# A change to a kernel

A Trainium2 kernel in Tile. Each change is traced through the code before it is run; then its result is given, and at the end why.

## The inputs

From the reference program:

~~~python
D_MODEL = 1024
BATCH = 1
SEQ = 1024
DEPTH = 2
MIX_WIDTH = D_MODEL
POOL_WIDTH = D_MODEL // 4
SG_WIDTH = D_MODEL // 4
SB_WIDTH = D_MODEL // 2
POOL_WINDOWS = (2, 4, 8, 16)
N_POOL_GROUPS = len(POOL_WINDOWS)
POOL_GW = POOL_WIDTH // N_POOL_GROUPS
CHUNK = 128
SG_HEADS = 4
SG_HD = SG_WIDTH // SG_HEADS
SB_HD = 64
SB_HEADS = SB_WIDTH // SB_HD
Q_BLOCK = 128
IN_COLS = POOL_WIDTH + 2 * SG_WIDTH + 3 * SB_WIDTH
D_FF = 4 * D_MODEL
EPS = 1e-6
kernel_name = "hybrid_pool_sgmlp_stickbreak_block"
_drawn_inputs = setup_inputs
def setup_inputs(seed: int = 0) -> dict:
    key = jax.random.key(seed)
    ks = jax.random.split(key, 16)
    f32 = jnp.float32
    nrm = lambda k, shape, s: jax.random.normal(k, shape, f32) * s
    return {
        "x": jax.random.normal(ks[0], (BATCH, SEQ, D_MODEL), f32),
        "norm1": 1.0 + nrm(ks[1], (DEPTH, D_MODEL), 0.02),
        "w_in": nrm(ks[2], (DEPTH, D_MODEL, IN_COLS), D_MODEL ** -0.5),
        "pool_w": nrm(ks[3], (DEPTH, N_POOL_GROUPS, POOL_GW, POOL_GW), POOL_GW ** -0.5),
        "pool_scale": 1.0 + nrm(ks[4], (DEPTH, POOL_WIDTH), 0.02),
        "sg_norm": 1.0 + nrm(ks[5], (DEPTH, SG_WIDTH), 0.02),
        "sg_w": nrm(ks[6], (DEPTH, SG_HEADS, CHUNK, CHUNK), 0.5 * CHUNK ** -0.5),
        "sg_b": 1.0 + nrm(ks[7], (DEPTH, SG_HEADS, CHUNK), 0.1),
        "w_out": nrm(ks[8], (DEPTH, MIX_WIDTH, D_MODEL), MIX_WIDTH ** -0.5),
        "norm2": 1.0 + nrm(ks[9], (DEPTH, D_MODEL), 0.02),
        "w_up": nrm(ks[10], (DEPTH, D_MODEL, D_FF), D_MODEL ** -0.5),
        "w_down": nrm(ks[11], (DEPTH, D_FF, D_MODEL), 0.5 * D_FF ** -0.5),
        "final_norm": 1.0 + nrm(ks[12], (D_MODEL,), 0.02),
    }
def setup_inputs(seed=0):
    import zlib
    import numpy as np
    out = dict(_drawn_inputs(seed))
    spreads = {}
    factors = {'norm1': 3.154, 'pool_scale': 6.15, 'sg_norm': 8.0, 'norm2': 4.087, 'final_norm': 2.892}
    for name, (base, spread) in spreads.items():
        noise = np.random.default_rng([zlib.crc32(name.encode()), seed]).standard_normal(out[name].shape)
        drawn = base * np.exp(spread * noise) if base else spread * noise
        out[name] = __import__('jax').numpy.asarray(drawn.astype(out[name].dtype))
    for name, factor in factors.items():
        out[name] = (out[name] * factor).astype(out[name].dtype)
    return out
~~~

## The kernel

This version passes the check below. Parts that the changes do not touch are left out, as marked.

~~~python
import concourse.bass as bass
import concourse.tile as tile
from concourse import mybir
from concourse.masks import make_identity
F32 = mybir.dt.float32
F32R = mybir.dt.float32r
AF = mybir.ActivationFunctionType
ALU = mybir.AluOpType
PSUM = bass.MemoryType.PSUM
P = 128
S = 1024
D = 1024
KT = D // P
CH = 512
NB = S // P
DEPTH = 2
NFT = 32
GRP = 4
# ... lines 19 to 24 stand in the diff
GELU_A = 0.044715
GELU_B = 1.5957691216057308
ISQ = 0.125
C_N1 = 0
C_N2 = C_N1 + DEPTH * KT
C_NF = C_N2 + DEPTH * KT
C_PS = C_NF + KT
C_IC = C_PS + DEPTH * 2
C_END = C_IC + 2 * PADW
def trunk_kernel(tc, xT, w_in, w_out, w_up, w_down, pool_w, sgw, sgb, sgn, cst, outT):
    nc = tc.nc
    per = tc.alloc_tile_pool(name="per", bufs=1) if False else None
    from contextlib import ExitStack
    with ExitStack() as ctx:
        per = ctx.enter_context(tc.tile_pool(name="per", bufs=1))
        pps = ctx.enter_context(tc.tile_pool(name="pps", bufs=1, space=PSUM))
        ident = per.tile([P, P], F32, name="ident")
        make_identity(nc, ident)
        ones = per.tile([P, 2], F32, name="ones")
        nc.vector.memset(ones, 1.0)
        mhalf = per.tile([P, 4], F32, name="mhalf")
        nc.vector.memset(mhalf, -0.5)
        cs = per.tile([P, C_END], F32, name="cs")
        nc.sync.dma_start(cs, cst)
        uid = [0]
        def nm(s):
            uid[0] += 1
            return f"{s}_{uid[0]}"
        def t512(tag, bufs, dt=F32, pool=None):
            return (pool or per).tile([P, CH], dt, tag=tag, name=nm(tag), bufs=bufs)
        def tmp():
# ... lines 56 to 62 stand in the diff
        xh, xl, rbc, rst = {}, {}, {}, {}
        acc = {}
        def split(hi, lo, src):
            nc.scalar.copy(hi, src)
            nc.vector.tensor_sub(lo, src, hi.bitcast(F32))
        def put_x(k, c, src, gain):
            g = cs[:, gain + k : gain + k + 1]
            h = t512("xh", 16, F32R)
            nc.scalar.activation(h, src, AF.Copy, scale=g)
            lo = t512("xl", 16, F32R)
            nc.vector.scalar_tensor_tensor(
                out=lo, in0=src, scalar=g, in1=h.bitcast(F32), op0=ALU.mult, op1=ALU.subtract
            )
            xh[k, c], xl[k, c] = h, lo
# ... lines 77 to 90 stand in the diff
            for b in range(4):
                for i, a in enumerate(acc[c]):
                    nc.tensor.matmul(
                        ps[:, 2 * b : 2 * b + 2], a[:, b * P : (b + 1) * P], ones, start=i == 0, stop=i == n - 1
                    )
            r = per.tile([P, 4], F32, tag="rst", name=nm("rst"), bufs=4)
            nc.vector.tensor_scalar(
                out=r, in0=ps[:, 0:8].rearrange("p (b two) -> p b two", two=2)[:, :, 0],
                scalar1=1.0 / D, scalar2=EPS, op0=ALU.mult, op1=ALU.add,
            )
            nc.gpsimd.tensor_tensor(out=r, in0=r, in1=mhalf, op=ALU.pow)
            pb = psm()
            for b in range(4):
                nc.tensor.matmul(pb[:, b * P : (b + 1) * P], r[:, b : b + 1].broadcast_to([P, P]), ident, start=True, stop=True)
            bc = t512("rbc", 3)
            nc.scalar.copy(bc, pb)
            rst[c], rbc[c] = r, bc
        def load_w(src, pool=None, tag="w", bufs=2):
            raw = per.tile([P, D], F32, tag="raw", name=nm("raw"), bufs=2)
            nc.sync.dma_start(raw, src)
            pool = pool or per
            h = pool.tile([P, D], F32R, tag=tag + "h", name=nm(tag + "h"), bufs=bufs)
            lo = pool.tile([P, D], F32R, tag=tag + "l", name=nm(tag + "l"), bufs=bufs)
            split(h, lo, raw)
            return h, lo
        def mm3(ps, wx, first, last):
            n = len(wx)
            for i, ((ah, al), (bh, bl)) in enumerate(wx):
                nc.tensor.matmul(ps, ah, bh, start=first and i == 0, stop=False)
                nc.tensor.matmul(ps, ah, bl, start=False, stop=False)
                nc.tensor.matmul(ps, al, bh, start=False, stop=last and i == n - 1)
        def proj(w, c):
            ps = psj()
            mm3(
                ps,
                [((w[0][:, k * P : (k + 1) * P], w[1][:, k * P : (k + 1) * P]), (xh[k, c], xl[k, c])) for k in range(KT)],
# ... lines 127 to 192 stand in the diff
                            sc = rst[c][:, o : o + 1]
                            nc.scalar.activation(t[:, o, :, 0:64], p3, AF.Copy, scale=sc)
                            nc.vector.scalar_tensor_tensor(
# ... lines 196 to 231 stand in the diff
                    prev, res = None, {}
                    for kc in ((0, 1) if c == 0 else (1,)):
                        lo = o * P if kc == c else 0
                        w = CH - lo
                        z = ap.tile([P, CH], F32, tag="z", name=nm("z"), bufs=3)
                        kt = kx[pr, h, kc]
                        nc.tensor.matmul(z[:, 0:w], qh[pr, h, c][:, qs], kt[:, lo:CH], start=True, stop=False)
                        nc.tensor.matmul(z[:, 0:w], ql[pr, c][HI[h], qs], kt[HI[h], lo:CH], start=False, stop=True)
                        s = t512("s", NS, F32, at)
                        a = t512("a", NA, F32, at)
                        nc.scalar.activation(s[:, lo:CH], z[:, 0:w], AF.Sigmoid, scale=-ISQ)
                        nc.scalar.activation(a[:, lo:CH], z[:, 0:w], AF.Sigmoid, scale=ISQ)
                        if prev is None:
                            for t, fill in ((s, 1.0), (a, 0.0)):
                                nc.gpsimd.affine_select(
                                    out=t[:, lo : lo + P], in_=t[:, lo : lo + P], pattern=[[1, P]],
                                    compare_op=ALU.is_gt, fill=fill, base=0, channel_multiplier=-1,
                                )
                        else:
                            nc.gpsimd.tensor_mul(a[:, 0:1], a[:, 0:1], prev[:, CH - 1 : CH])
                        sl = s[:, lo:CH]
                        nc.vector.tensor_tensor_scan(
                            sl, sl, sl, 1.0 if prev is None else prev[:, CH - 1 : CH], ALU.mult, ALU.bypass
                        )
                        eng = MUL[turn[0] % len(MUL)]
                        turn[0] += 1
                        eng.tensor_mul(a[:, lo + 1 : CH], a[:, lo + 1 : CH], s[:, lo : CH - 1])
# ... lines 259 to 318 stand in the diff
                return pop_.tile([P, CH], F32, tag="po", name=nm("po"), bufs=4)
            def psg():
                return pop_.tile([P, CH], F32, tag="pg", name=nm("pg"), bufs=2)
            misc[0] = psg
            yq = tc.tile_pool(name=f"yq{l}", bufs=1, side="right", reuse_waits="tile")
            yq_ = yq.__enter__()
            yh, yl = {}, {}
            def split_y(half):
                for k in range(4):
                    for c in (1, 0):
                        if half == 1:
                            src = yatt[k, c]
                        elif k < 2:
                            src = pa[k][:, c * CH : (c + 1) * CH]
                        else:
                            src = xu[k - 2, c]
                        h, lo = t512("yh", 8, F32R, yq_), t512("yl", 8, F32R, yq_)
                        split(h, lo, src)
# ... lines 337 to 343 stand in the diff
                            ps = pso()
                            mm3(
                                ps,
                                [
                                    (
                                        tuple(t[:, (me * 4 + k) * P : (me * 4 + k + 1) * P] for t in w),
                                        (yh[4 * half + k, c], yl[4 * half + k, c]),
                                    )
                                    for k in range(4)
                                ],
                                True, True,
                            )
                            evac(m, c, ps)
            x1 = {}
            def first(m, c, ps):
                xr = tmp()
                nc.sync.dma_start(xr, xres[l, m, c])
                x1[m, c] = t512("xh", 16)
                nc.vector.tensor_add(x1[m, c], ps, xr)
            with tc.tile_pool(name=f"mx{l}", bufs=1, reuse_waits="tile") as mx:
                def big(dt=F32):
# ... lines 365 to 388 stand in the diff
                        nc.vector.tensor_mul(xu[pr, c], ps, rbc[c])
                pw = tmp()[:, 0:256].rearrange("p (i d) -> p i d", i=2)
                nc.gpsimd.memset(pw, 0.0)
                for g in range(4):
                    r = slice((g % 2) * 64, (g % 2) * 64 + 64)
                    nc.sync.dma_start(pw[r, g // 2, r], pool_w[l, g])
                pwh = mx.tile([P, 2, P], F32R, name="pwh")
                nc.scalar.copy(pwh, pw)
                pwl = mx.tile([P, 2, P], F32R, name="pwl")
                nc.vector.tensor_sub(pwl, pw, pwh.bitcast(F32))
                for i in range(2):
                    a = pa[i]
                    cur, ln, wdw = a, S + PADW, 1
                    sums = {}
                    while wdw < WINDOWS[i][1]:
                        rows = slice(64, 128) if 2 * wdw == WINDOWS[i][1] else slice(0, 128)
                        nx = big()
                        ln -= wdw
                        nc.gpsimd.tensor_add(nx[rows, 0:ln], cur[rows, 0:ln], cur[rows, wdw : wdw + ln])
                        cur = nx
                        wdw *= 2
                        sums[wdw] = cur
                    E0 = S - PADW
                    for e in range(2):
                        rows = slice(64 * e, 64 * e + 64)
                        win = WINDOWS[i][e]
                        sm = sums[win]
                        ic = cs[rows, C_IC + i * PADW : C_IC + (i + 1) * PADW]
                        nc.vector.tensor_mul(sm[rows, E0:S], sm[rows, E0:S], ic)
                        nc.vector.tensor_sub(a[rows, E0:S], sm[rows, E0:S], a[rows, E0:S])
                        nc.vector.scalar_tensor_tensor(
                            out=a[rows, 0:E0], in0=sm[rows, 0:E0], scalar=1.0 / win, in1=a[rows, 0:E0],
                            op0=ALU.mult, op1=ALU.subtract,
                        )
                    dh = big(F32R)
                    nc.scalar.copy(dh[:, 0:S], a[:, 0:S])
                    dl = big(F32R)
                    nc.vector.tensor_sub(dl[:, 0:S], a[:, 0:S], dh[:, 0:S].bitcast(F32))
                    psc = cs[:, C_PS + 2 * l + i : C_PS + 2 * l + i + 1]
                    for c in (1, 0):
                        csl = slice(c * CH, (c + 1) * CH)
                        ps = psg()
                        mm3(ps, [((pwh[:, i, :], pwl[:, i, :]), (dh[:, csl], dl[:, csl]))], True, True)
                        nc.scalar.activation(a[:, csl], ps, AF.Copy, scale=psc)
                sw = tmp().rearrange("p (h t) -> p h t", h=4)
                nc.sync.dma_start(sw, sgw[l])
                nc.gpsimd.affine_select(
                    out=sw, in_=sw, pattern=[[0, 4], [-1, P]], compare_op=ALU.is_ge, fill=0.0,
                    base=0, channel_multiplier=1,
                )
                swh = mx.tile([P, 4, P], F32R, name="swh")
                nc.scalar.copy(swh, sw)
# ... lines 441 to 446 left out
                def gelu(dst, src, t):
                    nc.gpsimd.tensor_mul(t, src, src)
                    nc.gpsimd.tensor_scalar(out=t, in0=t, scalar1=GELU_A, scalar2=1.0, op0=ALU.mult, op1=ALU.add)
                    nc.gpsimd.tensor_mul(t, t, src)
                    nc.scalar.activation(t, t, AF.Sigmoid, scale=GELU_B)
                    nc.vector.tensor_mul(dst, src, t)
                for c in (1, 0):
                    x = xg[c]
                    t = big()[:, 0:S]
                    gelu(x, x, t)
                    ss = mx.tile([P, 4], F32, tag="ss", name=nm("ss"), bufs=2)
                    for o in range(4):
                        nc.scalar.activation(
                            t[:, o * 256 : (o + 1) * 256], x[:, o * 256 : (o + 1) * 256], AF.Square,
                            accum_out=ss[:, o : o + 1],
                        )
                    nc.vector.tensor_scalar(out=ss, in0=ss, scalar1=1.0 / 256, scalar2=EPS, op0=ALU.mult, op1=ALU.add)
                    nc.gpsimd.tensor_tensor(out=ss, in0=ss, in1=mhalf, op=ALU.pow)
                    for o in range(4):
                        sl = slice(o * 256, (o + 1) * 256)
                        nc.vector.scalar_tensor_tensor(
                            out=x[:, sl], in0=x[:, sl], scalar=ss[:, o : o + 1], in1=gn, op0=ALU.mult, op1=ALU.mult
                        )
                    vh = big(F32R)
                    nc.scalar.copy(vh[:, 0:S], x)
                    vl = big(F32R)
                    nc.vector.tensor_sub(vl[:, 0:S], x, vh[:, 0:S].bitcast(F32))
                    for pr in range(2):
                        u = xu[pr, c]
                        gelu(u, u, t512("gt", 3, F32, mx))
                        g = t512("gt", 3, F32, mx)
                        for b2 in range(2):
                            ps = psg()
                            for e in range(2):
                                o = 2 * b2 + e
                                vs = slice(o * 256 + pr * P, o * 256 + pr * P + P)
                                rhs = tuple(
                                    w_[:, 2 * pr : 2 * pr + 2, :].rearrange("p h t -> p (h t)") for w_ in (swh, swl)
                                )
                                mm3(ps[:, 256 * e : 256 * e + 256], [((vh[:, vs], vl[:, vs]), rhs)], True, True)
                            p4 = ps.rearrange("p (b h t) -> p b h t", b=2, h=2)
                            for h in range(2):
                                rows = slice(64 * h, 64 * h + 64)
                                nc.vector.tensor_add(
                                    g[rows, 256 * b2 : 256 * b2 + 256].rearrange("p (b t) -> p b t", b=2),
                                    p4[rows, :, h, :],
                                    sb[rows, pr, :].unsqueeze(1).broadcast_to([64, 2, P]),
                                )
                        nc.gpsimd.tensor_mul(u, u, g)
                split_y(1)
                out_proj(1, first)
            xap = tc.tile_pool(name=f"xa{l}", bufs=1, reuse_waits="tile")
            xap_ = xap.__enter__()
            xa = {}
            def second(m, c, ps):
                xa[m, c] = t512("xa", 16, F32, xap_)
                nc.vector.tensor_add(xa[m, c], ps, x1[m, c])
                put_x(m, c, xa[m, c], C_N2 + l * KT)
                add_sq(m, c, xa[m, c])
            split_y(0)
            out_proj(0, second)
            yq.__exit__(None, None, None)
            yp.__exit__(None, None, None)
            misc[0] = psg
            with tc.tile_pool(name=f"ml{l}", bufs=1, reuse_waits="tile") as ml:
                for c in (1, 0):
                    rms(c)
                for g in range(NFT // GRP):
# ... lines 515 to 521 stand in the diff
                            nc.vector.scalar_tensor_tensor(
                                out=r, in0=ps, scalar=0.0, in1=rbc[c], op0=ALU.max, op1=ALU.mult
                            )
                            h = t512("ah", 8, F32R, ml)
                            nc.scalar.activation(h, r, AF.Square)
                            nc.gpsimd.tensor_mul(r, r, r)
                            lo = t512("al", 8, F32R, ml)
# ... lines 529 to 538 stand in the diff
                            ps,
                            [((wd[f][0][:, msl], wd[f][1][:, msl]), (ah[f, c], al[f, c])) for f in range(GRP)],
                            True, True,
                        )
                        nc.vector.tensor_add(xa[m, c], ps, xa[m, c])
                        if last:
                            if l < DEPTH - 1:
                                put_x(m, c, xa[m, c], C_N1 + (l + 1) * KT)
                                nc.sync.dma_start(xres[l + 1, m, c], xa[m, c])
                            add_sq(m, c, xa[m, c])
                            if l == DEPTH - 1 and m == KT - 1:
                                rms(c)
                                for k in range(KT):
                                    o = tmp()
                                    nc.vector.scalar_tensor_tensor(
                                        out=o, in0=xa[k, c], scalar=cs[:, C_NF + k : C_NF + k + 1], in1=rbc[c],
                                        op0=ALU.mult, op1=ALU.mult,
                                    )
                                    nc.sync.dma_start(outT[k * P : (k + 1) * P, c * CH : (c + 1) * CH], o)
            xap.__exit__(None, None, None)
            pop.__exit__(None, None, None)
def _layout(i):
    import numpy as np
    f = lambda a: np.ascontiguousarray(a)
    x = i["x"]
    w_in = i["w_in"]
    L = w_in.shape[0]
    def mtiles(w):
        r, c = w.shape[1:]
        return w.reshape(L, r // P, P, c // P, P).transpose(0, 3, 2, 1, 4).reshape(L, c // P, P, r)
    def vtiles(w):
        c = w.shape[2]
        return w.reshape(L, 2, 4, P, c // 256, 256).transpose(0, 4, 1, 3, 2, 5).reshape(L, c // 128, P, 1024)
    out = {}
    out["xT"] = f(x[0, ::-1].T)
    out["w_in"] = f(np.concatenate([
        mtiles(w_in[:, :, 768:1280]),
        mtiles(w_in[:, :, 1280:1792]),
        mtiles(w_in[:, :, 0:256]),
        mtiles(w_in[:, :, 256:512]),
        vtiles(w_in[:, :, 1792:2304]),
        vtiles(w_in[:, :, 512:768]),
    ], axis=1))
    wo = i["w_out"].reshape(L, 2, 4, P, 4, 2, P)
    out["w_out"] = f(wo.transpose(0, 1, 4, 3, 5, 2, 6).reshape(L, 8, P, 1024))
    out["w_up"] = f(mtiles(i["w_up"]))
    out["w_down"] = f(i["w_down"].reshape(L, NFT, P, D))
    out["pool_w"] = f(i["pool_w"])
    out["sgw"] = f(i["sg_w"][:, :, ::-1, ::-1].transpose(0, 3, 1, 2))
    sgb = i["sg_b"][:, :, ::-1].reshape(L, 2, 2, 1, P)
    out["sgb"] = f(np.broadcast_to(sgb, (L, 2, 2, 64, P)).transpose(0, 2, 3, 1, 4).reshape(L, P, 2, P))
# ... lines 590 to 600 left out
def kernel(**inputs):
# ... lines 602 to 607 left out
    for name, a in arrs.items():
        arrays[f"in_{name}"] = a
        args.append(nc.dram_tensor(f"in_{name}", a.shape, mybir.dt.from_np(a.dtype), kind="ExternalInput").ap())
    args.append(nc.dram_tensor("out_T", (D, S), F32, kind="ExternalOutput").ap())
# ... lines 612 to 614 left out
    return r.results[0]["out_T"].T[::-1][None].copy()
~~~

## The check

Each version is built for the chip and then run in the instruction-level simulator with its race detector on. The run must end, and the outputs must be finite and agree with the reference within bounds. A version can fail by a data race, a semaphore race, a deadlock, NaN or inf, wrong values, a read of memory that it has not written, or a refusal by the build. The simulator fills memory that was never written with NaN and refuses most reads of bytes that still belong to an earlier tile. Tile gives a tile its slot at its first write; tiles of one tag take their slots in the order in which the code first writes them, while other ready work may be reordered; a deadlock over slots is found when the kernel is built.

## Change 1, to the kernel above

~~~diff
--- before.py
+++ after.py
@@ -19,6 +19,16 @@
 NS = 4
 NA = 7
 NBIG = 4
+BLK = (15, 11, 7, 3)
+def SCHED(fill, spread, vs, p0, v_steps, qk_steps):
+    fill[0] = p0[0:1] + vs[0:4]
+    fill[1] = p0[1:2]
+    fill[2] = vs[4:6]
+    fill[3] = vs[6:8]
+    spread(qk_steps(1), 4, 8)
+    spread(v_steps(1) + qk_steps(2), 8, 16)
+    spread(qk_steps(3), 16, 24)
+MULS = "pv"
 EPS = 1e-6
 WINDOWS = ((2, 4), (8, 16))
 PADW = 16
@@ -56,7 +66,7 @@
             return t512("tmp", 4)
         def psj():
             return pps.tile([P, CH], F32, tag="pj", name=nm("pj"), bufs=2)
-        MUL = (nc.gpsimd, nc.vector)
+        MUL = tuple({"p": nc.gpsimd, "v": nc.vector}[e] for e in MULS)
         misc = [None]
         def psm():
             return misc[0]()
@@ -77,14 +87,17 @@
         def add_sq(k, c, src, two=None):
             if k == 0:
                 acc[c] = []
-            if len(acc[c]) <= int(two is not None):
-                acc[c].append(t512("rbc", 3, F32, two if acc[c] else None))
-                nc.scalar.activation(acc[c][-1], src, AF.Square)
+            new = len(acc[c]) <= int(two is not None)
+            if new:
+                acc[c].append(t512("th", 2, F32, two) if acc[c] else t512("rbc", 3))
+            a = acc[c][k % len(acc[c])]
+            sq = a if new else tmp()
+            if two is None or k % 2:
+                nc.scalar.activation(sq, src, AF.Square)
             else:
-                sq = tmp()
-                nc.scalar.activation(sq, src, AF.Square)
-                a = acc[c][k % len(acc[c])]
-                (nc.vector if two and k % 2 else nc.gpsimd).tensor_add(a, a, sq)
+                nc.gpsimd.tensor_mul(sq, src, src)
+            if not new:
+                (nc.vector if two is not None and k % 2 else nc.gpsimd).tensor_add(a, a, sq)
         def rms(c):
             ps = psm()
             n = len(acc[c])
@@ -127,66 +140,67 @@
                 True, True,
             )
             return ps
-        def proj_tok(w2, c, evac):
-            for o in range(4):
+        def proj_tok(w2, c, o, out):
+            for k in range(KT):
+                xs_ = tuple(t[k, c][:, o * P : (o + 1) * P] for t in (xh, xl))
+                ws_ = tuple(t[:, (k % 4) * 256 : (k % 4 + 1) * 256] for t in w2[k // 4])
+                mm3(out, [(xs_, ws_)], k == 0, k == KT - 1)
+        def tok_steps(w2, start, evac):
+            bank = []
+            def step(c, o):
+                if o == 0:
+                    start(c)
                 if o % 2 == 0:
-                    ps = psj()
-                out = ps[:, (o % 2) * 256 : (o % 2) * 256 + 256]
-                mm3(
-                    out,
-                    [
-                        (
-                            (xh[k, c][:, o * P : (o + 1) * P], xl[k, c][:, o * P : (o + 1) * P]),
-                            tuple(t[:, (k % 4) * 256 : (k % 4 + 1) * 256] for t in w2[k // 4]),
-                        )
-                        for k in range(KT)
-                    ],
-                    True, True,
-                )
-                evac(o, out)
-        misc[0] = psj
+                    bank.append(psj())
+                out = bank[-1][:, (o % 2) * 256 : (o % 2) * 256 + 256]
+                proj_tok(w2, c, o, out)
+                evac(c, o, out)
+            return [lambda c=c, o=o: step(c, o) for c in (1, 0) for o in range(4)]
         xd = ctx.enter_context(tc.tile_pool(name="xd", bufs=1, space=bass.MemoryType.DRAM))
         xres = {}
         for k in range(KT):
             for c in (1, 0):
                 xres[0, k, c] = xT[k * P : (k + 1) * P, c * CH : (c + 1) * CH]
                 xres[1, k, c] = xd.tile([P, CH], F32, tag=f"xd{k}{c}", name=f"xd_{k}_{c}")
-        def load_v(l, hf):
-            return [load_w(w_in[l, 12 + 2 * hf + i]) for i in range(2)]
-        with tc.tile_pool(name="st", bufs=1) as st:
-            xs = {}
-            def load_x(c, ks):
-                for k in ks:
-                    xs[k, c] = st.tile([P, CH], F32, name=nm("xs"))
-                    nc.sync.dma_start(xs[k, c], xres[0, k, c])
-            def use_x(c, ks):
-                for k in ks:
-                    put_x(k, c, xs[k, c], C_N1)
-                    add_sq(k, c, xs[k, c], st)
-            load_x(1, range(2))
-            w2 = load_v(0, 0)
-            load_x(1, range(2, 8))
-            use_x(1, range(8))
-            rms(1)
-            load_x(0, range(8))
-            use_x(0, range(8))
+        order = []
+        for l in range(DEPTH):
+            order += [w_in[l, i] for i in (4, 0, 12, 13, 5, 1, 14, 15, 6, 2, 7, 3, 8, 9, 16, 17, 10, 11)]
+            order += [w_out[l, i] for i in (4, 5, 6, 7, 0, 1, 2, 3)]
+            order += [w_up[l, i] for i in range(NFT)]
+        ready = []
+        def prefetch():
+            if order:
+                ready.append(load_w(order.pop(0)))
+        def next_w():
+            if not ready:
+                prefetch()
+            w = ready.pop(0)
+            prefetch()
+            return w
         for l in range(DEPTH):
             yp = tc.tile_pool(name=f"yp{l}", bufs=1, side="right", reuse_waits="tile")
             yp_ = yp.__enter__()
             yatt = {}
+            arp = tc.tile_pool(name=f"ar{l}", bufs=1, side="right", reuse_waits="tile")
+            ar = arp.__enter__()
             with (
-                tc.tile_pool(name=f"ar{l}", bufs=1, side="right", reuse_waits="tile") as ar,
                 tc.tile_pool(name=f"at{l}", bufs=1, reuse_waits="tile") as at,
                 tc.tile_pool(name=f"ap{l}", bufs=1, space=PSUM, reuse_waits="tile") as ap,
             ):
-                v2 = {}
                 misc[0] = lambda: ap.tile([P, CH], F32, tag="z", name=nm("z"), bufs=3)
-                def do_v(hf, c, w2):
-                    for pr in (2 * hf, 2 * hf + 1):
-                        v2[pr, c] = (at if pr == 3 else ar).tile(
-                            [P, 4, 2, P], F32R, tag=("v0", "v1", "v0", "v3")[pr], name=nm("v"), bufs=2
-                        )
-                    def evac(o, ps):
+                v2, kx, qh, ql = {}, {}, {}, {}
+                HI = (slice(0, 64), slice(64, 128))
+                LO = (slice(64, 128), slice(0, 64))
+                def v_steps(hf):
+                    w2 = []
+                    def start(c):
+                        if not w2:
+                            w2.extend((next_w(), next_w()))
+                        for pr in (2 * hf, 2 * hf + 1):
+                            v2[pr, c] = (at if pr == 3 else ar).tile(
+                                [P, 4, 2, P], F32R, tag=("v0", "v1", "v0", "v3")[pr], name=nm("v"), bufs=2
+                            )
+                    def evac(c, o, ps):
                         for i in range(2):
                             t = v2[2 * hf + i, c]
                             p3 = ps[:, i * P : (i + 1) * P].rearrange("p (h d) -> p h d", h=2)
@@ -196,36 +210,37 @@
                                 out=t[:, o, :, 64:128], in0=p3, scalar=sc,
                                 in1=t[:, o, :, 0:64].bitcast(F32), op0=ALU.mult, op1=ALU.subtract,
                             )
-                    proj_tok(w2, c, evac)
-                kx, qh, ql = {}, {}, {}
-                HI = (slice(0, 64), slice(64, 128))
-                LO = (slice(64, 128), slice(0, 64))
-                def do_qk(pr):
-                    wk = load_w(w_in[l, 4 + pr])
-                    for c in (1, 0):
-                        ps = proj(wk, c)
-                        t = tmp()
-                        nc.vector.tensor_mul(t, ps, rbc[c])
-                        for h in range(2):
-                            kt = t512(f"kx{pr % 2}", 4, F32R, at if pr % 2 else ar)
-                            nc.scalar.copy(kt[HI[h]], t[HI[h]])
-                            nc.vector.tensor_sub(kt[LO[h]], t[HI[h]], kt[HI[h]].bitcast(F32))
-                            kx[pr, h, c] = kt
-                    wq = load_w(w_in[l, pr])
-                    for c in (1, 0):
-                        ps = proj(wq, c)
-                        t = tmp()
-                        nc.vector.tensor_mul(t, ps, rbc[c])
-                        qlo = t512("ql", 2, F32R, at)
-                        for h in range(2):
-                            qt = t512("qh", 4, F32R, at)
-                            nc.scalar.copy(qt[HI[h]], t[HI[h]])
-                            nc.gpsimd.tensor_scalar(
-                                out=qt[LO[h]], in0=t[HI[h]], scalar1=1.0, scalar2=0.0, op0=ALU.mult, op1=ALU.add
-                            )
-                            nc.vector.tensor_sub(qlo[HI[h]], t[HI[h]], qt[HI[h]].bitcast(F32))
-                            qh[pr, h, c] = qt
-                        ql[pr, c] = qlo
+                    return tok_steps(w2, start, evac)
+                def k_evac(pr, c, ps):
+                    t = tmp()
+                    nc.vector.tensor_mul(t, ps, rbc[c])
+                    for h in range(2):
+                        kt = t512(f"kx{pr % 2}", 4, F32R, at if pr % 2 else ar)
+                        nc.scalar.copy(kt[HI[h]], t[HI[h]])
+                        nc.vector.tensor_sub(kt[LO[h]], t[HI[h]], kt[HI[h]].bitcast(F32))
+                        kx[pr, h, c] = kt
+                def q_evac(pr, c, ps):
+                    t = tmp()
+                    nc.vector.tensor_mul(t, ps, rbc[c])
+                    qlo = t512("ql", 2, F32R, at)
+                    for h in range(2):
+                        qt = t512("qh", 4, F32R, at)
+                        nc.scalar.copy(qt[HI[h]], t[HI[h]])
+                        nc.gpsimd.tensor_scalar(
+                            out=qt[LO[h]], in0=t[HI[h]], scalar1=1.0, scalar2=0.0, op0=ALU.mult, op1=ALU.add
+                        )
+                        nc.vector.tensor_sub(qlo[HI[h]], t[HI[h]], qt[HI[h]].bitcast(F32))
+                        qh[pr, h, c] = qt
+                    ql[pr, c] = qlo
+                def qk_steps(pr):
+                    w = []
+                    def step(c, evac, new):
+                        if new:
+                            w.append(next_w())
+                        evac(pr, c, proj(w[-1], c))
+                    return [
+                        lambda c=c, evac=evac: step(c, evac, c == 1) for evac in (k_evac, q_evac) for c in (1, 0)
+                    ]
                 def sticks(pr, h, i):
                     c, o = divmod(i, 4)
                     qs = slice(o * P, (o + 1) * P)
@@ -259,60 +274,92 @@
                         prev = s
                         res[kc] = a
                     return res
-                def attend(pr):
-                    for c in (1, 0):
-                        y = t512("y", 8, F32, yp_)
-                        yatt[pr, c] = y
-                        for j in ((3, 2) if c == 1 else (1, 0)):
-                            for h in range(2):
-                                aw = [sticks(pr, h, 2 * j + e) for e in range(2)]
-                                po = ap.tile([P, CH], F32, tag="av", name=nm("av"), bufs=1)
-                                kbs = [2 * j + 1, 2 * j] + list(range(2 * j + 2, NB))
-                                for u in range(0, len(kbs), 2):
-                                    pt = ap.tile([P, CH], F32, tag="t", name=nm("t"), bufs=2)
-                                    wd, spans = 0, []
-                                    for kb in kbs[u : u + 2]:
-                                        st = wd
-                                        for qq in range(2):
-                                            if kb < 2 * j + qq:
-                                                continue
-                                            kc, ko = divmod(kb, 4)
-                                            nc.tensor.transpose(
-                                                pt[:, wd : wd + P], aw[qq][kc][:, ko * P : (ko + 1) * P], ident
-                                            )
-                                            wd += P
-                                        spans.append((kb, st, wd))
-                                    th = t512("th", 2, F32R, at)
-                                    nc.scalar.copy(th[:, 0:wd], pt[:, 0:wd])
-                                    tl = t512("tl", 2, F32R, at)
-                                    nc.vector.tensor_sub(tl[:, 0:wd], pt[:, 0:wd], th[:, 0:wd].bitcast(F32))
-                                    for kb, b0, b1 in spans:
-                                        vv = v2[pr, kb // 4][:, kb % 4, h, :]
-                                        out = po[:, 0 : b1 - b0]
-                                        nc.tensor.matmul(out, vv, th[:, b0:b1], start=kb == kbs[0], stop=False)
-                                        nc.tensor.matmul(out, vv, tl[:, b0:b1], start=False, stop=kb == kbs[-1])
-                                ysl = slice((j % 2) * 256, (j % 2) * 256 + 256)
-                                yt = at.tile([P, 256], F32, tag="yt", name=nm("yt"), bufs=2)
-                                nc.scalar.copy(yt[HI[h]], po[LO[h], 0:256])
-                                nc.vector.tensor_add(y[HI[h], ysl], po[HI[h], 0:256], yt[HI[h]])
+                def attend(pr, c, j, h, aw):
+                    po = ap.tile([P, CH], F32, tag="av", name=nm("av"), bufs=1)
+                    kbs = [2 * j + 1, 2 * j] + list(range(2 * j + 2, NB))
+                    for u in range(0, len(kbs), 2):
+                        pt = ap.tile([P, CH], F32, tag="t", name=nm("t"), bufs=2)
+                        wd, spans = 0, []
+                        for kb in kbs[u : u + 2]:
+                            b0 = wd
+                            for qq in range(2):
+                                if kb < 2 * j + qq:
+                                    continue
+                                kc, ko = divmod(kb, 4)
+                                nc.tensor.transpose(pt[:, wd : wd + P], aw[qq][kc][:, ko * P : (ko + 1) * P], ident)
+                                wd += P
+                            spans.append((kb, b0, wd))
+                        th = t512("th", 2, F32R, at)
+                        nc.scalar.copy(th[:, 0:wd], pt[:, 0:wd])
+                        tl = t512("tl", 2, F32R, at)
+                        nc.vector.tensor_sub(tl[:, 0:wd], pt[:, 0:wd], th[:, 0:wd].bitcast(F32))
+                        for kb, b0, b1 in spans:
+                            vv = v2[pr, kb // 4][:, kb % 4, h, :]
+                            out = po[:, 0 : b1 - b0]
+                            nc.tensor.matmul(out, vv, th[:, b0:b1], start=kb == kbs[0], stop=False)
+                            nc.tensor.matmul(out, vv, tl[:, b0:b1], start=False, stop=kb == kbs[-1])
+                    if (pr, c) not in yatt:
+                        yatt[pr, c] = t512("y", 8, F32, yp_)
+                    ysl = slice((j % 2) * 256, (j % 2) * 256 + 256)
+                    yt = at.tile([P, 256], F32, tag="yt", name=nm("yt"), bufs=2)
+                    nc.scalar.copy(yt[HI[h]], po[LO[h], 0:256])
+                    nc.vector.tensor_add(yatt[pr, c][HI[h], ysl], po[HI[h], 0:256], yt[HI[h]])
                 turn = [0]
-                if l > 0:
-                    w2 = load_v(l, 0)
-                    rms(1)
-                do_v(0, 1, w2)
+                xs = {}
+                def load_x(c, ks):
+                    for k in ks:
+                        xs[k, c] = t512(*(("a", NA) if len(xs) % 11 < 7 else ("s", NS)), F32, at)
+                        nc.sync.dma_start(xs[k, c], xres[0, k, c])
+                def use_x(c):
+                    for k in range(KT):
+                        put_x(k, c, xs[k, c], C_N1)
+                    for k in range(KT):
+                        add_sq(k, c, xs[k, c], at)
+                if l == 0:
+                    load_x(1, range(1))
+                    prefetch()
+                    load_x(1, range(1, 4))
+                    prefetch()
+                    load_x(1, range(4, 8))
+                    use_x(1)
+                    load_x(0, range(8))
+                wkq = [ready.pop(0) if ready else next_w() for _ in range(2)]
+                pkq = [psj(), psj()]
+                for k in range(KT):
+                    for w, ps in zip(wkq, pkq):
+                        mm3(ps, [(tuple(t[:, k * P : (k + 1) * P] for t in w), (xh[k, 1], xl[k, 1]))], k == 0, k == KT - 1)
+                rms(1)
+                if l == 0:
+                    use_x(0)
                 rms(0)
-                do_v(0, 0, w2)
-                do_qk(0)
-                attend(0)
-                do_qk(1)
-                attend(1)
-                w2 = load_v(l, 1)
-                for c in (1, 0):
-                    do_v(1, c, w2)
-                do_qk(2)
-                attend(2)
-                do_qk(3)
-                attend(3)
+                k_evac(0, 1, pkq[0])
+                q_evac(0, 1, pkq[1])
+                units = [(pr, c, j, h) for pr in range(4) for c, j in ((1, 3), (1, 2), (0, 1), (0, 0)) for h in range(2)]
+                fill = {}
+                def spread(steps, lo, hi):
+                    cost = [BLK[units[n][2]] for n in range(lo, hi)]
+                    done, tot = 0, 0
+                    for n in range(lo, hi):
+                        tot += cost[n - lo]
+                        upto = -(-len(steps) * tot // sum(cost))
+                        fill.setdefault(n, []).extend(steps[done:upto])
+                        done = upto
+                vs = v_steps(0)
+                p0 = [
+                    lambda: k_evac(0, 0, proj(wkq[0], 0)),
+                    lambda: q_evac(0, 0, proj(wkq[1], 0)),
+                ]
+                SCHED(fill, spread, vs, p0, v_steps, qk_steps)
+                pend = None
+                for n, (pr, c, j, h) in enumerate(units):
+                    aw = [sticks(pr, h, 2 * j + e) for e in range(2)]
+                    for f in fill.get(n, ()):
+                        f()
+                    if pend is not None:
+                        attend(*pend)
+                    pend = (pr, c, j, h, aw)
+                attend(*pend)
+            arp.__exit__(None, None, None)
             pop = tc.tile_pool(name=f"po{l}", bufs=1, space=PSUM, reuse_waits="tile")
             pop_ = pop.__enter__()
             def pso():
@@ -337,7 +384,7 @@
                         yh[4 * half + k, c], yl[4 * half + k, c] = h, lo
             def out_proj(half, evac):
                 for mp in range(4):
-                    w = load_w(w_out[l, half * 4 + mp])
+                    w = next_w()
                     for me in range(2):
                         m = 2 * mp + me
                         for c in (1, 0):
@@ -365,24 +412,24 @@
                     return mx.tile([P, S + PADW], dt, tag="big", name=nm("big"), bufs=NBIG)
                 pa, xg, xu = [], {}, {}
                 for i in range(2):
-                    w = load_w(w_in[l, 8 + i])
+                    w = next_w()
                     a = yq_.tile([P, S + PADW], F32, tag="pa", name=nm("pa"), bufs=2)
                     nc.vector.memset(a[:, S : S + PADW], 0.0)
                     for c in (1, 0):
                         ps = proj(w, c)
                         nc.vector.tensor_mul(a[:, c * CH : (c + 1) * CH], ps, rbc[c])
                     pa.append(a)
-                w2 = load_v(l, 2)
-                for c in (1, 0):
+                w2 = []
+                def gstart(c):
+                    if not w2:
+                        w2.extend((next_w(), next_w()))
                     xg[c] = yq_.tile([P, S], F32, tag="xg", name=nm("xg"), bufs=2)
-                    proj_tok(
-                        w2, c,
-                        lambda o, ps: nc.scalar.activation(
-                            xg[c][:, o * 256 : (o + 1) * 256], ps, AF.Copy, scale=rst[c][:, o : o + 1]
-                        ),
-                    )
+                def gevac(c, o, ps):
+                    nc.scalar.activation(xg[c][:, o * 256 : (o + 1) * 256], ps, AF.Copy, scale=rst[c][:, o : o + 1])
+                for f in tok_steps(w2, gstart, gevac):
+                    f()
                 for pr in range(2):
-                    w = load_w(w_in[l, 10 + pr])
+                    w = next_w()
                     for c in (1, 0):
                         ps = proj(w, c)
                         xu[pr, c] = t512("xu", 4, F32, yq_)
@@ -515,7 +562,7 @@
                     last = g == NFT // GRP - 1
                     ah, al = {}, {}
                     for f in range(GRP):
-                        w = load_w(w_up[l, g * GRP + f])
+                        w = next_w()
                         for c in (1, 0):
                             ps = proj(w, c)
                             r = tmp()
@@ -529,10 +576,10 @@
                             nc.vector.tensor_sub(lo, r, h.bitcast(F32))
                             ah[f, c], al[f, c] = h, lo
                     wd = [load_w(w_down[l, g * GRP + f], ml, "d", 4) for f in range(GRP)]
-                    order = [(m, c) for m in range(KT) for c in (1, 0)]
+                    mcs = [(m, c) for m in range(KT) for c in (1, 0)]
                     if last and l == DEPTH - 1:
-                        order = [(m, c) for c in (1, 0) for m in range(KT)]
-                    for m, c in order:
+                        mcs = [(m, c) for c in (1, 0) for m in range(KT)]
+                    for m, c in mcs:
                         ps = pso()
                         msl = slice(m * P, (m + 1) * P)
                         mm3(
~~~

### Trace

1. The diff, hunk by hunk.
 - Constants: `BLK`, `SCHED`, `MULS`.
 - `MUL` is built from `MULS = "pv"`, giving the same pair gpsimd, vector.
 - `add_sq`: the second accumulator moves to tag `th` of the `two` pool. Squares with even k run on gpsimd.
 - `proj_tok` does one `o`. `tok_steps` yields 8 closures over pairs of `psj()` banks (tag `pj`, 2 slots).
 - Pool `st` and `load_v` go. `order`, `ready`, `prefetch`, `next_w` feed weights through the unchanged `load_w` (tags `raw`, `wh`, `wl`, 2 slots each).
 - `do_v`, `do_qk` become `v_steps`, `k_evac`, `q_evac`, `qk_steps`.
 - `attend` handles one (pr, c, j, h). A loop over 32 units runs the sticks, then the `fill` steps, then the previous unit's `attend`.
 - `xs` tiles use tags `a` and `s`. The first K and Q products use `pkq`.
 - Output, pool, gate and MLP weights come from `next_w()`. The inner `order` becomes `mcs`.

2. Does each consumer get its own weight? `order` runs 4, 0, 12, 13, 5, 1, 14, 15, 6, 2, 7, 3, 8, 9, 16, 17, 10, 11. Consumers run: `wkq` takes 4 and 0; `v_steps(0)` 12, 13; `qk_steps(1)` 5, 1; `v_steps(1)` 14, 15; `qk_steps(2)` 6, 2; `qk_steps(3)` 7, 3; pool 8, 9; gate 16, 17; `xu` 10, 11. `w_out` is 4..7 then 0..3, which matches `out_proj(1, first)` before `out_proj(0, second)`. The order agrees, and the rename to `mcs` keeps the MLP loop from replacing the outer list.

3. `add_sq` with `two = at`: k=0 appends an `rbc` tile and k=1 a `th` tile; both are written directly, because `sq = a if new else tmp()`. From k=2, `a = acc[c][k % 2]` was already written. Gpsimd multiplies SBUF tiles only in the printed calls (`xs`, `xa`), so the Trainium skill's bar on GpSimd in PSUM is not met. With `two` None, only k=0 is new. `rbc` order at layer 0 is acc1, bc1, acc0, bc0; the fourth takes acc1's slot after `rms(1)`. Closed.

4. `xs`: 16 tiles. `len(xs) % 11 < 7` sends indices 0..6 to `a`, 7..10 to `s`, 11..15 to `a`. Chunk 1 is read by `use_x(1)` before `load_x(0, range(8))` needs its `a` slots again. The `s` count is exactly 4. Closed.

5. PSUM: `pj` 2, `z` 3, `av` 1, `t` 2, so 8 banks of 2 KiB. That fills the memory exactly.

6. Weight slots at layer 0. The two `prefetch()` calls in the `l == 0` branch load 4 and 0, giving `ready = [4, 0]`, with `wh` slot A = weight 4 and slot B = weight 0. `wkq = [ready.pop(0) if ready else next_w() for _ in range(2)]` pops both without further loading. They are read by the `pkq` matmuls for chunk 1, and again for chunk 0 by `p0`: `k_evac(0, 0, proj(wkq[0], 0))` and `q_evac(0, 0, proj(wkq[1], 0))`. Weight 0 therefore lives until `p0[1]`.

7. When does the third weight come? `fill[0] = p0[0:1] + vs[0:4]` and `fill[1] = p0[1:2]`. In unit 0, `p0[0]` runs first, which is the last read of weight 4. Then `vs[0]` calls `start(1)`, and `w2.extend((next_w(), next_w()))` runs. First call: `ready` is empty, so weight 12 is loaded and popped, and 13 is prefetched. Second call: 13 is popped and 5 prefetched.
 The `wh` writes are thus 4, 0, 12, 13, 5. Weight 12 takes slot A after `p0[0]`. Weight 13 needs slot B, which is held by weight 0 until `p0[1]`, a step of unit 1. `wl` is the same.

8. Is that only a delay? Could `p0[1]` be moved ahead of the stalled V steps? Each V step runs k = 0..7 with `w2[k // 4]`, so k = 4..7 reads weight 13. None of `vs[0]`..`vs[3]` can finish before 13 is written. `p0[1]` depends on `xh[k, 0]`, `xl[k, 0]`, `wkq[1]` and a `pj` bank. The first three exist, so the bank decides.

9. `pj` in order of first write, two slots:
 - tile 1: `pkq[0]`, freed by `k_evac(0, 1, pkq[0])`
 - tile 2: `pkq[1]`, freed by `q_evac(0, 1, pkq[1])`
 - tile 3: `p0[0]`, freed by its `k_evac`
 - tile 4: `vs[0]`, `vs[1]` share it
 - tile 5: `vs[2]`, `vs[3]` share it
 - tile 6: `p0[1]`

 Tiles 4 and 5 can be started with weight 12 (k = 0..3), so they occupy both slots. Neither is released until its k = 7 products and `evac` are done, and those need 13. Tile 6 needs one of those two slots. Tiles of one tag are first written in code order, so tile 6 cannot go ahead of tile 5 and use the bank that tile 3 freed.

10. The cycle: `p0[1]` waits for a `pj` bank; the banks wait for `vs[0..3]`; those wait for weight 13 in `wh` and `wl`; 13 waits for the release of weight 0; that release waits for `p0[1]`. Could another release break it? The remaining `wh` slot holds 12, which is read through `vs[7]` in `fill[3]`. The `rms` banks use `z`, not `pj`, so they add none. `wd` uses tags `dh` and `dl`, so it gives no slot to `wh`. The cycle is closed with no outside way out, and no reordering of ready work removes it.

11. Layer 1 has the same shape: one weight (4) is already in `ready`, 0 comes from `next_w()`, 12 is prefetched, and 13 again needs weight 0's slot.

12. Remaining places, briefly. `a` slots: two adjacent chunk-0 units want 4 + 4 = 8 tiles of `NA = 7`. The eighth waits on `attend` of the earlier unit, which needs only its own `a` tiles and the `t`, `av`, `th`, `tl` tags, so that work is ready and proceeds. No cycle.
 `v0` tiles for pr 2 are requested in `fill[8]` before `attend` of unit 7 in code, but that `attend` uses no `pj` bank, so it can run and free them.
 `qh` for pr 1: shares 11, 11, 15, 15 of 52 place one step in each of units 4..7, so the last q chunk comes after unit 7's sticks. Closed.
 Pr 2's twelve steps, over running costs 3, 6, 13, 20, 31, 42, 57, 72, end at unit 15, ahead of unit 16's sticks. Closed.

13. Weighing: operands, order, banks and counts hold, apart from the split of `p0` around `vs[0:4]`. That holds weight 0 in one of two weight slots while the V steps need both slots and take both `pj` banks. The fault is certain on every schedule and would be met while the kernel is being built, before any value exists. The forecast is a slot deadlock.

Verdict before the run: it deadlocks (chance of passing: 5 in 100).

### Result

The version deadlocked.

~~~text
DeadlockException: Deadlock detected!
Tile wh_102_428 (needed by I-430, InstTensorCopy from kernel.py::76) is waiting for a slot of tag 'wh' of pool 'per' (bufs=2); all of that tag's slots are held by wh_99_422, wh_9_118.
Tile pj_117_580 (needed by I-581, InstMatmult from kernel.py::132) is waiting for a slot of tag 'pj' of pool 'pps' (bufs=2); all of that tag's slots are held by pj_109_440, pj_110_497.
Tile raw_169_892 (needed by I-893, InstDMACopy from kernel.py::123) is waiting for a slot of tag 'raw' of pool 'per' (bufs=2); all of that tag's slots are held by raw_101_426, raw_104_432.
Tile th_151_822 (needed by I-823, InstTensorCopy from kernel.py::293) is waiting for a slot of tag 'th' of pool 'at0' (bufs=2); all of that tag's slots are held by th_124_621, th_139_723.
Tile t_177_932 (needed by I-933, InstMatmult from kernel.py::289) is waiting for a slot of tag 't' of pool 'ap0' (bufs=2); all of that tag's slots are held by t_150_818, t_153_830.
If the tiles on a line above must be live at the same time, raise bufs= for their tag or give some of them another tag.
  line 659, in kernel: with tile.TileContext(nc) as tc:
~~~

## Trying a fix

Steps 7 to 10 found this fault. `wh_102_428` is weight 13, held off by `wh_99_422` (weight 12) and `wh_9_118` (weight 0). `pj_117_580` is the bank of `p0[1]`, held off by `pj_109_440` and `pj_110_497` of `vs[0:4]`.

~~~diff
--- before.py
+++ after.py
@@ -22,6 +22,5 @@
 BLK = (15, 11, 7, 3)
 def SCHED(fill, spread, vs, p0, v_steps, qk_steps):
-    fill[0] = p0[0:1] + vs[0:4]
-    fill[1] = p0[1:2]
+    fill[0] = p0[0:2] + vs[0:4]
     fill[2] = vs[4:6]
     fill[3] = vs[6:8]
~~~

With both `p0` steps ahead of `vs[0:4]`, weight 0 has its last read before weight 13 asks for its slot, in both layers. The `pj` banks of `p0` need only weights 4 and 0. The four `qh` and two `ql` slots hold pair 0 exactly, so the earlier step needs no more. `fill.get(n, ())` allows an empty unit 1. The remaining risk is a fault that the build never reached: `q_evac` in unit 22 must wait for unit 23's sticks, which appear free to run. Chance of passing: 77 in 100.

The patched version passed the check.

The pass confirms that taking `p0[1]` before the V steps ends the deadlock; on a chip the patched version was not run. The patch cures the fault, in both layers, since both build `fill` through `SCHED`. It gives up one placement: unit 1 no longer has a projection of its own between its sticks and the `attend` of unit 0. The rest of the change stands. The wait of unit 22 on unit 23 closed no ring.

## Why change 1 failed

Two rules decide the case. Tile frees a slot only after the last use of its tile, and tiles of one tag get their slots in code order, so no reordering lets a later tile pass a waiting one. Before the change, `do_qk` loaded each weight directly before its `proj` calls, and `do_v` had finished with its pair by then: every weight's last use preceded the load that took its slot.

On a chip. The build stops while the instructions are being ordered, so no program exists and nothing reaches a chip.

The trace in hindsight. The cause is the real one. Steps 6 to 10 decided it, and the run of the patched version bears it out.

Some side statements are false or too wide. Step 1: "Squares with even k run on gpsimd" holds only where `two` is passed, and of the MLP weights only `w_up` comes from `next_w()`, since `wd` still calls `load_w`.

Step 3: "only in the printed calls (`xs`, `xa`)" is wrong about `xa`: `second` passes no `two`, so `nc.scalar.activation` squares it, and in `add_sq` only `xs` reaches `nc.gpsimd.tensor_mul`.

Step 12: "needs only its own `a` tiles and the `t`, `av`, `th`, `tl` tags" leaves out that `attend` also reads `v2[pr, kb // 4]` and writes `y` and `yt`. Of the `v0` tiles for pr 2, only that of chunk 1 is requested in `fill[8]`: `start(0)` belongs to the fifth V step, which `spread` puts in unit 12. The verdict rests on none of these.

The patched version keeps `NA = 7` and the `fill` steps ahead of `attend`, and it passed, so neither causes a second deadlock there.

To carry over. When uses of tiles are moved across a schedule, list each tag's tiles in first-write order beside the step holding each last read. Then check that no last read waits, directly or through other tiles, for a slot that can be freed only after the tile waiting on that last read has been written.
